# A change to a kernel

A Trainium2 kernel in raw Bass. Each change is traced through the code before it is run; then its result is given, and at the end why.

## The inputs

From the reference program:

~~~python
D_MODEL = 1024
BATCH = 1
SEQ = 256
DEPTH = 1
DEC_BATCH = 1
DEC_SEQ = 1024
PAST_LEN = 256
GRID_W = 64
NA_HEADS = 8
NA_HEAD_DIM = D_MODEL // 16
NA_WIDTH = NA_HEADS * NA_HEAD_DIM
NA_KH = 8
NA_KW = 16
POOL_WINDOWS = (2, 4, 8, 16)
POOL_GROUPS = 4
POOL_WIDTH = D_MODEL // 4
POOL_GROUP_DIM = POOL_WIDTH // POOL_GROUPS
CONV_WIDTH = D_MODEL // 4
CONV_K = 31
N_BRANCH = 3
N_IN = 3 * NA_WIDTH + POOL_WIDTH + 2 * CONV_WIDTH + N_BRANCH * D_MODEL
FFN_HIDDEN = ((8 * D_MODEL + 3 * 256 - 1) // (3 * 256)) * 256
N_MOD = 6
EPS = 1e-6
NEG_INF = -1e30
kernel_name = "hybrid_na_pool_conv_prefix_dit_step"
_drawn_inputs = setup_inputs
def setup_inputs(seed: int = 0) -> dict:
    key = jax.random.key(seed)
    ks = jax.random.split(key, 32)
    def nrm(k, shape, scale):
        return scale * jax.random.normal(k, shape, jnp.float32)
    D = D_MODEL
    kv_shape = (DEC_BATCH, DEPTH, PAST_LEN, NA_HEADS, NA_HEAD_DIM)
    return {
        "x_prompt": nrm(ks[0], (BATCH, SEQ, D), 1.0),
        "x_sample": nrm(ks[1], (DEC_BATCH, DEC_SEQ, D), 1.0),
        "cache_k": nrm(ks[2], kv_shape, 1.0),
        "cache_v": nrm(ks[3], kv_shape, 1.0),
        "c": nrm(ks[4], (DEC_BATCH, D), 1.0),
        "c_ctx": nrm(ks[5], (D,), 1.0),
        "w_mod": nrm(ks[6], (DEPTH, D, N_MOD * D), 0.5 * D ** -0.5),
        "b_mod": nrm(ks[7], (DEPTH, N_MOD * D), 0.02),
        "norm1_g": 1.0 + nrm(ks[8], (DEPTH, D), 0.05),
        "norm2_g": 1.0 + nrm(ks[9], (DEPTH, D), 0.05),
        "w_in": nrm(ks[10], (DEPTH, D, N_IN), D ** -0.5),
        "b_gate": nrm(ks[11], (DEPTH, N_BRANCH * D), 0.02),
        "rpb": nrm(ks[12], (DEPTH, NA_HEADS, 2 * NA_KH - 1, 2 * NA_KW - 1), 0.1),
        "w_oa": nrm(ks[13], (DEPTH, NA_WIDTH, D), NA_WIDTH ** -0.5),
        "w_pool": nrm(ks[14], (DEPTH, POOL_GROUPS, POOL_GROUP_DIM, POOL_GROUP_DIM), POOL_GROUP_DIM ** -0.5),
        "pool_scale": 1.0 + nrm(ks[15], (DEPTH, POOL_WIDTH), 0.05),
        "w_ob": nrm(ks[16], (DEPTH, POOL_WIDTH, D), POOL_WIDTH ** -0.5),
        "w_dw": nrm(ks[17], (DEPTH, CONV_K, CONV_WIDTH), CONV_K ** -0.5),
        "b_dw": nrm(ks[18], (DEPTH, CONV_WIDTH), 0.02),
        "conv_norm_g": 1.0 + nrm(ks[19], (DEPTH, CONV_WIDTH), 0.05),
        "conv_norm_b": nrm(ks[20], (DEPTH, CONV_WIDTH), 0.02),
        "w_oc": nrm(ks[21], (DEPTH, CONV_WIDTH, D), CONV_WIDTH ** -0.5),
        "w_out": nrm(ks[22], (DEPTH, D, D), D ** -0.5),
        "w_gu": nrm(ks[23], (DEPTH, D, 2 * FFN_HIDDEN), D ** -0.5),
        "w_down": nrm(ks[24], (DEPTH, FFN_HIDDEN, D), FFN_HIDDEN ** -0.5),
        "final_g": 1.0 + nrm(ks[25], (D,), 0.05),
    }
def setup_inputs(seed=0):
    import zlib
    import numpy as np
    out = dict(_drawn_inputs(seed))
    spreads = {}
    factors = {'cache_k': 6.071,
     'cache_v': 5.044,
     'norm2_g': 3.706,
     'b_gate': 8.0,
     'rpb': 64.0,
     'pool_scale': 7.856,
     'b_dw': 8.0,
     'conv_norm_g': 8.0,
     'conv_norm_b': 33.991}
    for name, (base, spread) in spreads.items():
        noise = np.random.default_rng([zlib.crc32(name.encode()), seed]).standard_normal(out[name].shape)
        drawn = base * np.exp(spread * noise) if base else spread * noise
        out[name] = __import__('jax').numpy.asarray(drawn.astype(out[name].dtype))
    for name, factor in factors.items():
        out[name] = (out[name] * factor).astype(out[name].dtype)
    return out
~~~

## The kernel

This version passes the check below. Parts that the changes do not touch are left out, as marked.

~~~python
import collections
from contextlib import ExitStack
import numpy as np
import concourse.bass as bass
from concourse import mybir
F32 = mybir.dt.float32
FR = mybir.dt.float32r
ACT = mybir.ActivationFunctionType
ALU = mybir.AluOpType
AX = mybir.AxisListType.X
P = 128
D = 1024
KD = D // P
LAT, CTX, PAST = 1024, 256, 256
T = LAT + CTX
NT = T // P
CHUNKS = ((0, 512), (512, LAT), (LAT, T))
HEADS, DH = 8, 64
NAW = HEADS * DH
KH, KW, GW = 8, 16, 64
# ... lines 21 to 24 left out
HID = 2816
# ... lines 26 to 29 left out
P_COL, A_COL, G_COL, GATE_COL = 3 * NAW, 3 * NAW + PW, 3 * NAW + PW + CW, 3 * NAW + PW + 2 * CW
OFF = {}
# ... lines 32 to 42 left out
SLOTS = 14
WIN = 10
class Ctx:
    pass
def mod_bias(g, a, b, source, done):
    bm = g.cols[:, OFF["b_mod"] + a * KD:OFF["b_mod"] + b * KD]
    g.nc.vector.tensor_tensor(g.mod[:, a * KD:b * KD, :], source.rearrange("p (m j) -> p m j", j=2),
                              bm.rearrange("p (m j) -> p m j", j=1).broadcast_to([P, (b - a) * KD, 2]), ALU.add).then_inc(done, 1)
def mod_gain(g, n, gain, part, done):
    gv = g.cols[:, OFF[gain]:OFF[gain] + KD].rearrange("p (m j) -> p m j", j=1).broadcast_to([P, KD, 2])
    g.nc.vector.scalar_tensor_tensor(g.gain[:, n, :, :], g.mod[:, part * KD:(part + 1) * KD, :], 1.0, gv,
                                     ALU.add, ALU.mult).then_inc(done, 1)
class Pipe:
    def __init__(self, g, ctx):
        nc = g.nc
        sb = lambda name, shape, dt=F32: ctx.enter_context(nc.sbuf_tensor(name, shape, dt))
        sem = lambda name: ctx.enter_context(nc.semaphore(name))
        self.raw = sb("w_raw", [P, KD * P])
        self.hi = sb("w_hi", [P, 2, KD * P], FR)
        self.lo = sb("w_lo", [P, 2, KD * P], FR)
# ... lines 63 to 66 left out
MIX_COLS = ([G_COL, A_COL, G_COL + P, A_COL + P, P_COL, P_COL + P]
            + [2 * NAW + i * P for i in range(4)] + [NAW + i * P for i in range(4)] + [i * P for i in range(4)])
MIX = len(MIX_COLS)
U_V, U_K, U_Q = 6, 10, 14
U_MEAN, U_VAR, U_POOL = 11, 12, 13
RING = 4
# ... lines 73 to 87 left out
JOBS = mixer_jobs()
# ... lines 89 to 94 left out
def products(nc, out, wh, wl, ah, al, k, cols, first, last):
    for part, (w, a) in enumerate(((wh, ah), (wh, al), (wl, ah))):
        mm = nc.tensor.matmul(out, w, a[:, k, cols[0]:cols[1]], start=(first and part == 0), stop=(last and part == 2))
    return mm
# ... lines 99 to 102 left out
def front_engines(g, W, held):
    nc = g.nc
    with ExitStack() as ctx:
# ... lines 106 to 109 left out
        sb = lambda name, shape, dt=F32: ctx.enter_context(nc.sbuf_tensor(name, shape, dt))
# ... lines 111 to 159 left out
        STEPS = 2 * KD
        modp = g.aux[:, 1, 0:2 * 3 * KD]
        banks = g.ps_all[:, 0:4, :]
        RB = g.ps_all[:, 0:3, :].rearrange("p b n -> p (b n)")[:, 0:T]
        rows = g.ps_all[0:2, 4:8, :].rearrange("p b n -> p (b n)")
        mod_cols = g.ps_all[:, 3, 0:4 * KD]
        PAIRS = [(c, f) for c in range(3) for f in range(KD)]
        flip = g.ps_all[:, 4:6, :]
        def token_pieces(a, b):
            return [(a, b, 0 if b <= LAT else 1)]
        def after(n):
            return (d_free if by_vector(JOBS[n]) else a_free), freed(n)
# ... lines 172 to 176 left out
        def sync(sp):
            def load_w(u):
                if u:
                    sp.wait_ge(W.lo_ready, u)
                col = MIX_COLS[u] if u < MIX else GATE_COL + (u - MIX) * D
                sp.dma_start(W.raw[:, :].rearrange("p (k n) -> p k n", n=P), wv[:, :, col:col + P]).then_inc(W.raw_in, 48)
# ... lines 183 to 186 left out
            def load_mod(n):
                if n >= 2:
                    sp.wait_ge(acc_step, STEPS * (n - 1))
# ... lines 190 to 202 left out
            def store_tokens(u):
                sp.wait_ge(tok_ready, turns(u + 1))
                if u >= U_K:
                    col = (u - U_K) * P
                    sp.dma_start(g.d["new_k"][:, col:col + P].rearrange("(t p) n -> p t n", p=P), kt_ctx[:, :, :]).then_inc(tok_stored, 32)
                    return
                col = (u - U_V) * P
                sp.dma_start(g.d["v"][:, col:col + P].rearrange("(t p) n -> p t n", p=P), vt[:, :, :]).then_inc(tok_stored, 16)
                sp.dma_start(g.d["new_v"][:, col:col + P].rearrange("(t p) n -> p t n", p=P), vt[:, 8:10, :]).then_inc(tok_stored, 16)
            sp.dma_start(g.ident[:, :], g.d["ident"]).then_inc(const_in, 16)
            sp.dma_start(g.cols[:, :], g.d["cols"]).then_inc(const_in, 16)
# ... lines 214 to 275 left out
        def tensor(pe):
            def bank(n):
                if n >= RING:
                    pe.wait_ge(*after(n - RING))
                return g.ps_all[:, n % RING, :]
            def unit_chunk(u, c):
# ... lines 282 to 286 left out
                for k in range(KD):
# ... lines 288 to 290 left out
                    mm = products(nc, out[:, 0:b - a], W.hi[:, u % 2, w], W.lo[:, u % 2, w], g.AH, g.AL, k, (a, b), k == 0, k == KD - 1)
                mm.then_inc(done, 1)
            def modulation(n):
                pe.wait_ge(acc_step, STEPS * (n + 1))
# ... lines 295 to 407 left out
        def scalar(act):
            def split(u):
# ... lines 410 to 412 left out
                nc.scalar.activation(W.hi[:, u % 2, :], W.raw[:, :], ACT.Copy).then_inc(W.hi_ready, 1)
            def evacuate(u, c):
                n = JOB["unit", u, c]
                a, b = CHUNKS[c]
                ps = g.ps_all[:, n % RING, :]
# ... lines 418 to 453 left out
            def upper(n):
# ... lines 455 to 458 left out
                else:
# ... lines 460 to 463 left out
                    for p, q, j in token_pieces(a, b):
                        last = nc.scalar.activation(normed[:, n % 3, p - a:q - a], xn[:, f, p:q], ACT.Identity,
                                                    bias=g.mod[:, f, j:j + 1], scale=g.gain[:, 0, f, j:j + 1])
                    last.then_inc(act_scaled, 1)
                    act.wait_ge(act_scaled, n // 2 + 1)
                nc.scalar.activation(g.AH[:, f, a:b], normed[:, n % 3, 0:b - a], ACT.Copy).then_inc(ah_ready, 1)
            act.wait_ge(const_in, 32)
            nc.scalar.activation(g.cs[:, :], g.cols[:, 0:2 * KD], ACT.Silu).then_inc(silu_ready, 1)
# ... lines 472 to 480 left out
            nc.scalar.activation(tok[:, 1, :], tok[:, 0, :], ACT.Sqrt, bias=g.eps[:, 0:1], scale=1.0 / D).then_inc(root_ready, 1)
# ... lines 482 to 488 left out
            for u in range(MIX):
# ... lines 490 to 506 left out
                if u == U_VAR:
                    for c in range(3):
# ... lines 509 to 511 left out
                        nc.scalar.activation(sig[:, a:b], g.ps_all[:, n % RING, 0:b - a], ACT.Sqrt, bias=g.eps[:, 0:1], scale=1.0 / CW).then_inc(a_free, 1)
                if u == U_POOL:
                    for t in range(2):
                        for c in range(3):
# ... lines 516 to 518 left out
                            nc.scalar.activation(ppad[:, t, a:b], g.ps_all[:, n % RING, 0:b - a], ACT.Copy,
                                                 scale=g.cols[:, OFF["pool_scale"] + t:OFF["pool_scale"] + t + 1]).then_inc(a_free, 1)
                    split(u + 2)
                if u == 15:
                    for t in range(2):
                        act.wait_ge(ln_step, 1 + 2 * (t + 1))
                        for n, at in ((LAT, 0), (CTX, CCTX)):
                            x = conv[:, t, at:at + n]
                            nc.scalar.activation(x, x, ACT.Silu, bias=g.cols[:, OFF["cn_b"] + t:OFF["cn_b"] + t + 1],
                                                 scale=g.cols[:, OFF["cn_g"] + t:OFF["cn_g"] + t + 1]).then_inc(silu_ready, 1)
            act.wait_ge(mod_used, NG)
            nc.scalar.activation(g.mod[:, 2 * KD:5 * KD, :], modp.rearrange("p (m j) -> p m j", j=2), ACT.Copy).then_inc(mod_out, 1)
        def vector(dve):
            def lower(u):
                dve.wait_ge(W.hi_ready, u + 1)
                nc.vector.tensor_tensor(W.lo[:, u % 2, :], W.raw[:, :], W.hi[:, u % 2, :].bitcast(F32), ALU.subtract).then_inc(W.lo_ready, 1)
            def modulation(n):
# ... lines 536 to 539 left out
                for k in range(KD):
                    for j in range(2):
# ... lines 542 to 544 left out
                        else:
                            dve.wait_ge(acc_step, STEPS * n + 2 * k + j - 1)
                            nc.vector.scalar_tensor_tensor(acc, w, c, acc, ALU.mult, ALU.add).then_inc(acc_step, 1)
            def glu_out(t):
                for c in range(3):
# ... lines 550 to 552 left out
                    for _, c0, w, tok in [p for p in PIECES if p[0] == c]:
                        at = padded(tok, HALF, HALF + LAT + HALF)
                        last = nc.vector.tensor_tensor(glu[:, t, at:at + w], g.ps_all[:, n % RING, c0:c0 + w], sig[:, tok:tok + w], ALU.mult)
                    last.then_inc(d_free, 1)
            def taps(first, last):
                wd, bd = OFF["w_dw"], OFF["b_dw"]
                for k in range(first, min(last, CONV_K)):
                    for t in range(2):
                        w = g.cols[:, wd + t * CONV_K + k:wd + t * CONV_K + k + 1]
                        if k == 0:
                            nc.vector.tensor_scalar(conv[:, t, :], glu[:, t, 0:CV], w, g.cols[:, bd + t:bd + t + 1], ALU.mult, ALU.add).then_inc(conv_step, 1)
                        else:
                            dve.wait_ge(conv_step, 2 * k + t - 1)
                            nc.vector.scalar_tensor_tensor(conv[:, t, :], glu[:, t, k:k + CV], w, conv[:, t, :], ALU.mult, ALU.add).then_inc(conv_step, 1)
            def window_sum(out, a, b):
                nc.vector.tensor_tensor(out, a, b, ALU.add).then_inc(pool_step, 1)
# ... lines 569 to 585 left out
            def centre():
                for c in range(3):
                    n = JOB["mean", 0, c]
                    dve.wait_ge(done, n + 1)
                    for t in range(2):
                        for _, c0, w, tok in [p for p in PIECES if p[0] == c]:
                            at = padded(tok, 0, CCTX)
                            last = nc.vector.scalar_tensor_tensor(conv[:, t, at:at + w], g.ps_all[:, n % RING, c0:c0 + w], -1.0 / CW, conv[:, t, at:at + w], ALU.mult, ALU.add)
# ... lines 594 to 601 left out
            def late_mod():
                dve.wait_ge(mod_out, 1)
                mod = g.mod[:, 2 * KD:5 * KD, :]
                nc.vector.tensor_tensor(mod, mod, g.cols[:, OFF["b_mod"] + 2 * KD:OFF["b_mod"] + 5 * KD].rearrange("p (m j) -> p m j", j=1).broadcast_to([P, 3 * KD, 2]),
                                        ALU.add).then_inc(mod_step, 1)
                dve.wait_ge(mod_step, 1)
                mod_gain(g, 1, "norm2_g", 4, mod_step)
            def scaled(n):
# ... lines 610 to 613 left out
                for p, q, j in token_pieces(a, b):
                    last = nc.vector.tensor_scalar(normed[:, n % 3, p - a:q - a], xn[:, f, p:q], g.gain[:, 0, f, j:j + 1],
                                                   g.mod[:, f, j:j + 1], ALU.mult, ALU.add)
                last.then_inc(t_ready, 1)
            def rest(n):
# ... lines 619 to 621 left out
                nc.vector.tensor_tensor(g.AL[:, f, a:b], normed[:, n % 3, 0:b - a], g.AH[:, f, a:b].bitcast(F32), ALU.subtract).then_inc(al_ready, 1)
# ... lines 623 to 693 left out
        return Engines(sync, tensor, scalar, vector, gpsimd, ((mod_step, 2), (branch_stored, 16 * 6)), after, signals)
V_PARTS = ((0, 4), (4, 8), (8, 10))
QT = NT
# ... lines 697 to 710 left out
GATES = 3 * KD
BESIDE = 21
TURN, TIMES = 2, 3
STEPS = HEADS * QT
STEPS_END = STEPS + TIMES
UNIT_PIECES = 3 * KD
LEAD = 2 * UNIT_PIECES
def pieces_before(s):
    return LEAD + (BESIDE * UNIT_PIECES - LEAD) * s // STEPS_END
# ... lines 720 to 724 left out
class Gates:
    def __init__(self, g, ctx, W):
        sem = lambda name: ctx.enter_context(g.nc.semaphore(name))
        self.W = W
        self.staged = ctx.enter_context(g.nc.sbuf_tensor("gate_rows", [P, 2, CHUNKS[0][1]], F32))
        self.done, self.free, self.stored = sem("gate_done"), sem("gate_free"), (sem("gate_stored0"), sem("gate_stored1"))
        self.rows = g.nc.dram_tensor("gates", (GATES, P, T), F32, kind="Internal").ap()
def attention_engines(g, G, sem, front):
    nc = g.nc
    W, staged = G.W, G.staged
    g_done, g_free, g_stored = G.done, G.free, G.stored
    with ExitStack() as ctx:
        sb = lambda name, shape, dt=F32: ctx.enter_context(nc.sbuf_tensor(name, shape, dt))
# ... lines 738 to 741 left out
        KA = sb("KA", [P, 2, KW_], FR)
        KB = sb("KB", [P, 2, KW_], FR)
        VV = sb("VV", [P, 2, NT + 2, 2 * DH], FR)
        bias = sb("bias", [P, 2, SLOTS + WIN, GW])
        col_mask = sb("col_mask", [P, GW])
        row_mask = sb("row_mask", [P, WIN])
        prob = sb("prob", [P, 3, PCOLS])
        PT = sb("PT", [P, 2, 7, 2 * P], FR)
# ... lines 750 to 759 stand in the diff
        scored, max_step, max_ready, exp_ready, sum_step, sum_ready, normal = (
            sem("scored"), sem("max_step"), sem("max_ready"), sem("exp_ready"), sem("sum_step"), sem("sum_ready"), sem("normalised"))
        t_done, p_hi, p_lo = (sem("t_done0"), sem("t_done1")), (sem("p_hi0"), sem("p_hi1")), (sem("p_lo0"), sem("p_lo1"))
        times_v, summed_v, olo_ready, out_ready, out_stored = (sem("times_v"), sem("summed_v"), sem("olo_ready"),
                                                               sem("out_ready"), sem("out_stored"))
        NL = LAT // P
        HT = T // 2
        def b0(s):
            return (s // QT) * NL + min(s % QT, NL)
        def chunks_ending(s):
            return [q for q in range(3 * BESIDE) if chunk_step(q) == s]
# ... lines 771 to 776 left out
        def sync(sp):
            def load_w(u):
                sp.wait_ge(W.lo_ready, MIX + u)
                col = GATE_COL + (u % 3) * D + (u // 3) * P
                sp.dma_start(W.raw[:, :].rearrange("p (k n) -> p k n", n=P), wv[:, :, col:col + P]).then_inc(W.raw_in, 48)
# ... lines 782 to 799 left out
            def store_gate(q):
                u, c = q // 3, q % 3
                a, b = CHUNKS[c]
                sp.wait_ge(g_free, q + 1)
                sp.dma_start(G.rows[u, :, a:b], staged[:, q % 2, 0:b - a]).then_inc(g_stored[q % 2], 16)
            def store_out(h, half):
                sp.wait_ge(out_ready, 2 * h + half + 1)
                sp.dma_start(out_rows[h * 64:h * 64 + 64, half * HT:(half + 1) * HT], OT[0:64, half * HT:(half + 1) * HT]).then_inc(out_stored, 16)
            sp.wait_ge(*front.ends[0])
# ... lines 809 to 817 left out
            for s in range(STEPS_END + 1):
# ... lines 819 to 836 left out
                for u in units_freed(s - 3):
                    if 0 < u <= BESIDE - 2:
                        load_w(u + 3)
            store_out(HEADS - 1, 1)
            sp.wait_ge(out_stored, 16 * 2 * HEADS)
            for b in range(2):
                sp.wait_ge(g_stored[b], 16 * ((3 * BESIDE + 1 - b) // 2))
        def tensor(pe):
            def gate_piece(x):
                q, k = x // KD, x % KD
                u, c = q // 3, q % 3
                a, b = CHUNKS[c]
# ... lines 849 to 860 stand in the diff
                b, n = s // QT % 2, s % QT
                if n == 0:
                    pe.wait_ge(q_lo, s // QT + 1)
                    pe.wait_ge(k_lo, s // QT + 1)
                if s:
                    pe.wait_ge(exp_ready, s)
                q = QS[:, b, n * P:(n + 1) * P]
                plan = tile_plan(n)
# ... lines 869 to 881 left out
                        pe.wait_ge(p_lo[bank], b0(s) if bank == 0 else s)
                        for j, _ in bl:
                            mm = nc.tensor.transpose(psT[:, j * P:(j + 1) * P], prob[:, s % 3, j * P:(j + 1) * P], g.ident[:, :])
                        mm.then_inc(t_done[bank], 1)
            def value(s):
                b, n = s // QT % 2, s % QT
                if n == 0:
                    pe.wait_ge(v_lo, s // QT + 1)
# ... lines 890 to 900 stand in the diff
            for s in range(STEPS_END):
                x0, x1 = pieces_before(s), pieces_before(s + 1)
                if s < STEPS:
                    scores(s)
                for x in range(x0, (x0 + x1) // 2):
                    gate_piece(x)
                if 0 <= s - TURN < STEPS:
                    turn(s - TURN)
                for x in range((x0 + x1) // 2, x1):
                    gate_piece(x)
                if 0 <= s - TIMES < STEPS:
                    value(s - TIMES)
        def scalar(act):
            def split(u):
# ... lines 915 to 917 left out
                nc.scalar.activation(W.hi[:, u % 2, :], W.raw[:, :], ACT.Copy).then_inc(W.hi_ready, 1)
            def prepare(what, h):
# ... lines 920 to 924 left out
                    act.wait_ge(q_in, h * 32 + 32)
                    nc.scalar.activation(QS[:, b, :], kq_src[:, 0:T], ACT.Copy, scale=DH ** -0.5).then_inc(q_hi, 1)
                elif what == "v":
                    act.wait_ge(v_in, h * 32 + 32)
                    nc.scalar.activation(VV[:, b, :, 0:DH], vb_src[:, 0:NT + 2, :], ACT.Copy).then_inc(v_hi, 1)
            def gate_out(q):
                u, c = q // 3, q % 3
                n = CHUNKS[c][1] - CHUNKS[c][0]
                act.wait_ge(g_done, q + 1)
# ... lines 934 to 940 stand in the diff
                c = st[:, s % 4, :]
                pr = prob[:, s % 3, :]
                if plan:
                    nc.scalar.activation(pr[:, 0:plan[1]], pr[:, 0:plan[1]], ACT.Exp, bias=c[:, 2:3], accum_out=c[:, 3:4])
                nc.scalar.activation(pr[:, LOCAL:PCOLS], psS[:, LOCAL:PCOLS], ACT.Exp, bias=c[:, 2:3], accum_out=c[:, 4:5]).then_inc(exp_ready, 1)
            def upper(s):
                if s >= 2:
                    act.wait_ge(times_v, s - 1)
                for bank, bl in enumerate(blocks(s % QT)):
                    if bl:
                        act.wait_ge(t_done[bank], (b0(s) if bank == 0 else s) + 1)
                        j0, j1 = bl[0][0], bl[-1][0] + 1
                        nc.scalar.activation(PT[:, s % 2, j0:j1, 0:P], psT[:, j0 * P:j1 * P].rearrange("p (j n) -> p j n", n=P), ACT.Copy).then_inc(p_hi[bank], 1)
            def lower_rows(h, half):
                act.wait_ge(summed_v, h * QT + (half + 1) * (QT // 2))
                if 2 * h + half:
                    act.wait_ge(out_ready, 2 * h + half)
                nc.scalar.activation(OLO[:, :], OT[64:P, half * HT:(half + 1) * HT], ACT.Copy).then_inc(olo_ready, 1)
            split(1)
            act.wait_ge(*front.ends[1])
# ... lines 961 to 967 left out
            for s in range(STEPS_END + 1):
# ... lines 969 to 972 left out
                if s < STEPS:
                    exponential(s)
                if 0 <= s - TURN < STEPS:
                    upper(s - TURN)
                for u in units_freed(s - 1):
                    if 0 < u <= BESIDE - 2:
# ... lines 979 to 991 left out
        def vector(dve):
# ... lines 993 to 998 left out
            def maximum(s):
# ... lines 1000 to 1005 left out
                if not plan:
                    nc.vector.tensor_reduce(c[:, 2:3], psS[:, LOCAL:PCOLS], AX, ALU.max, negate=True).then_inc(max_ready, 1)
# ... lines 1008 to 1011 left out
                nc.vector.tensor_reduce(c[:, 1:2], psS[:, LOCAL:PCOLS], AX, ALU.max).then_inc(max_step, 1)
                nc.vector.tensor_tensor_reduce(prob[:, s % 3, 0:plan[1]], psS[:, 0:plan[1]],
                                               bias[:, b, slot:slot + plan[1] // GW, :].rearrange("p a n -> p (a n)"),
                                               1.0, -3.0e38, ALU.add, ALU.max, c[:, 0:1]).then_inc(max_step, 1)
                dve.wait_ge(max_step, 2 * (b0(s) + 1))
                nc.vector.tensor_scalar(c[:, 2:3], c[:, 0:1], c[:, 1:2], -1.0, ALU.max, ALU.mult).then_inc(max_ready, 1)
            def total(s):
                c = st[:, s % 4, :]
                dve.wait_ge(exp_ready, s + 1)
                if tile_plan(s % QT):
                    nc.vector.tensor_tensor(c[:, 4:5], c[:, 3:4], c[:, 4:5], ALU.add).then_inc(sum_step, 1)
                    dve.wait_ge(sum_step, b0(s) + 1)
                nc.vector.reciprocal(c[:, 5:6], c[:, 4:5]).then_inc(sum_ready, 1)
            def lower(s):
                for bank, bl in enumerate(blocks(s % QT)):
                    if bl:
                        dve.wait_ge(p_hi[bank], (b0(s) if bank == 0 else s) + 1)
                        j0, j1 = bl[0][0], bl[-1][0] + 1
                        nc.vector.tensor_tensor(PT[:, s % 2, j0:j1, P:2 * P], psT[:, j0 * P:j1 * P].rearrange("p (j n) -> p j n", n=P),
                                                PT[:, s % 2, j0:j1, 0:P].bitcast(F32), ALU.subtract).then_inc(p_lo[bank], 1)
            def gather(s):
                h, n = s // QT, s % QT
# ... lines 1034 to 1040 stand in the diff
                nc.vector.tensor_tensor(rows, rows, OLO[:, :], ALU.add).then_inc(out_ready, 1)
            prepare(0)
            for s in range(STEPS_END + 1):
                h, n = s // QT, s % QT
                if s < STEPS:
                    maximum(s)
                if 0 <= s - 1 < STEPS:
                    total(s - 1)
                if 0 <= s - TIMES - 1 < STEPS:
                    gather(s - TIMES - 1)
                if 0 <= s - TURN < STEPS:
# ... lines 1052 to 1059 left out
        def gpsimd(pool):
            def lower(u):
                pool.wait_ge(W.hi_ready, MIX + u + 1)
                nc.gpsimd.tensor_tensor(W.lo[:, u % 2, :], W.raw[:, :], W.hi[:, u % 2, :].bitcast(F32), ALU.subtract).then_inc(W.lo_ready, 1)
            def prepare(what, h):
# ... lines 1065 to 1068 left out
                elif what == "v":
                    pool.wait_ge(v_hi, h + 1)
                    nc.gpsimd.tensor_tensor(VV[:, b, :, DH:2 * DH], vb_src[:, 0:NT + 2, :], VV[:, b, :, 0:DH].bitcast(F32), ALU.subtract).then_inc(v_lo, 1)
                elif what == "b":
                    pool.wait_ge(b_in, h * 32 + 32)
                    nc.gpsimd.tensor_tensor(bias[:, b, 0:SLOTS, :], vb_src[:, :, ::-1],
                                            col_mask[:, :].rearrange("p (a n) -> p a n", a=1).broadcast_to([P, SLOTS, GW]), ALU.add).then_inc(table, 2)
                    pool.wait_ge(table, 2 * h + 2)
                    nc.gpsimd.tensor_tensor(bias[:, b, SLOTS:SLOTS + WIN, :], bias[:, b, KH // 2 - 2:KH // 2 - 2 + WIN, :],
                                            row_mask[:, :].rearrange("p (a n) -> p a n", n=1).broadcast_to([P, WIN, GW]), ALU.add).then_inc(table_ready, 1)
# ... lines 1079 to 1092 left out
            for s in range(STEPS_END):
                h, n = s // QT, s % QT
                if 0 <= s - 1 < STEPS:
                    normalise(s - 1)
                if s == QT:
                    clear(g, front.signals)
                for u in units_freed(s - 1):
                    if 0 < u <= BESIDE - 2:
                        lower(u + 2)
                if h + 1 < HEADS:
                    if n == 1:
                        prepare("k", h + 1)
                    elif n == 3:
                        prepare("b", h + 1)
# ... lines 1107 to 1113 stand in the diff
    rows, width = 2 * KH - 1, 2 * GW - 1
    return bass.AP(tensor=rpb.tensor, offset=rpb.offset + ((2 * i + b) * rows + first) * width,
                   ap=[[1, GW], [width, SLOTS], [1, GW]])
RCH = ((0, 512), (512, LAT), (LAT, T))
FIRST_PASS, SECOND_PASS = (0, 2), (1,)
WIDE = 512
UNITS_WO = GATES + KD
UNITS_FFN = UNITS_WO + KD
# ... lines 1122 to 1132 left out
def rear_jobs():
    jobs = [("gate", u, c) for u in range(BESIDE, GATES) for c in range(3)]
# ... lines 1135 to 1147 left out
SLOTS_OF = {"P1": (0,), "P2": (1,), "P6": (4,), "P5": (5,), "P7": (6,), "P4": (3,), "P3": (7,), "X0": (0, 1), "X1": (2, 3)}
# ... lines 1149 to 1188 left out
READ = {"P2": 0, "P6": 4, "P5": 8, "P3": 12}
# ... lines 1190 to 1221 left out
def rear_engines(g, G, sem, attention):
    nc = g.nc
    W, g_stored = G.W, G.stored
    with ExitStack() as ctx:
        R0 = g.operands_end + 4 * (KD * P) * 5
        at = lambda name, shape, offset, dt=F32: nc.alloc_sbuf_tensor_at(name, shape, dt, offset=R0 + offset)
        ROW = 4 * KD * T
# ... lines 1229 to 1231 left out
        staged = at("last_gates", [P, 2, WIDE], 2 * ROW + 18432)
        X = [at("X0", [P, KD, WIDE], 0), at("X1", [P, KD, WIDE], 16384), at("X2", [P, KD, CTX], 32768)]
# ... lines 1234 to 1300 left out
        Q0, Q1 = 3 * BESIDE, 3 * GATES
        MERGED = 3 * KD
        STEPS = 2 * KD
# ... lines 1304 to 1313 left out
        def bank_of(job):
            return g.ps_all[:, REAR_AT[job] % R_RING, :]
# ... lines 1316 to 1319 left out
        def slot(n):
            ring = (n + 4) % SLOT_RING
            if ring < 4:
                half = slice((ring % 2) * WIDE, (ring % 2 + 1) * WIDE)
                return W.hi[:, ring // 2, half], W.lo[:, ring // 2, half]
# ... lines 1325 to 1358 left out
        def down_bank(name, m):
            if name == "ctx":
                return g.ps_all[:, 4 + m // 2, (m % 2) * CTX:(m % 2 + 1) * CTX]
            return g.ps_all[:, 4 * (ROUND[name] % 2) + m, :]
        def final_bank(job):
            return g.ps_all[:, FINAL_AT[job] % FINAL_RING, :]
# ... lines 1365 to 1400 left out
        def down_split(x, pipe, n):
            if n % 4 in (0, 3):
                both = pipe[:, n % 4 // 3, :].rearrange("p (j n) -> p j n", j=2)
            else:
                both = x[:, 2 * (n % 4) - 2:2 * (n % 4), WIDE:LAT]
            return both if DOWN[n][0] == "ctx" else both[:, 0, :]
        def down_weights(n):
            return down_split(g.AH, W.hi, n), down_split(g.AL, W.lo, n)
        def token_split(n):
            w = chunk(2) if DOWN[n][0] == "ctx" else WIDE
            return g.AH[:, n % 4, 0:w], g.AL[:, n % 4, 0:w]
# ... lines 1412 to 1418 left out
        def weights(u):
# ... lines 1420 to 1422 left out
            return W.hi[:, (MIX + u) % 2, :], W.lo[:, (MIX + u) % 2, :]
# ... lines 1424 to 1429 left out
        def sync(sp):
            def load_w(u):
                sp.wait_ge(W.lo_ready, MIX + u)
                raw8 = W.raw[:, :].rearrange("p (k n) -> p k n", n=P)
                if u < GATES:
                    col = GATE_COL + (u % 3) * D + (u // 3) * P
                    sp.dma_start(raw8, wv[:, :, col:col + P]).then_inc(W.raw_in, 48)
# ... lines 1437 to 1444 left out
                else:
                    side, h = FFN[u - UNITS_FFN]
                    col = h * P + (HID if side == "b" else 0)
                    sp.dma_start(raw8, gu[:, :, col:col + P]).then_inc(W.raw_in, 48)
            def load_down(n):
# ... lines 1450 to 1452 left out
                if n == 0:
                    sp.wait_ge(W.lo_ready, MIX + UNITS_DOWN)
                    sp.wait_ge(acc_step, STEPS * KD)
# ... lines 1456 to 1491 left out
            def load_gates(q):
# ... lines 1493 to 1498 left out
                if i * 3 + 2 >= BESIDE:
# ... lines 1500 to 1503 left out
            def store_gate(q):
# ... lines 1505 to 1507 left out
                sp.dma_start(G.rows[u, :, a:b], staged[:, q % 2, 0:b - a]).then_inc(g_stored[q % 2], 16)
# ... lines 1509 to 1521 left out
            def load_pair(p):
# ... lines 1523 to 1526 left out
                col = (p % 2) * HID + (p // 2 + 1) * 2 * P
                sp.dma_start(w_pair[p % 2][:, :, :], gu[:, :, col:col + 2 * P]).then_inc(pair_in[p % 2], 16)
# ... lines 1529 to 1538 left out
            def load_gate2(n):
                if n:
                    sp.wait_ge(acc_step, STEPS * n)
# ... lines 1542 to 1573 left out
            load_w(BESIDE + 2)
# ... lines 1575 to 1583 left out
            for q in range(Q0 + 3, Q1):
                store_gate(q)
                if q % 3 == 2:
                    load_w(GATES + q // 3 - BESIDE)
# ... lines 1588 to 1666 left out
        def tensor(pe):
# ... lines 1668 to 1676 left out
            def row_product(job, u, c, ready=None):
                a, b = RCH[c]
                hi, lo = weights(u)
                out = bank(job)
                for k in range(KD):
# ... lines 1682 to 1684 left out
                    mm = products(nc, out[:, 0:b - a], hi[:, w], lo[:, w], g.AH, g.AL, k, (a, b), k == 0, k == KD - 1)
                mm.then_inc(done, 1)
            def project(i, c, j):
                a, b = RCH[c]
                _, k0, tiles, _ = PROJ[j]
                hi, lo = weights(GATES + i)
# ... lines 1691 to 1693 left out
                for n, k in enumerate(tiles):
                    w = slice((k0 + n) * P, (k0 + n + 1) * P)
                    mm = products(nc, out[:, 0:b - a], hi[:, w], lo[:, w], BH, BL, k, (a, b), n == 0, n == len(tiles) - 1)
# ... lines 1697 to 1728 left out
            operands = {"P1": (g.AH, g.AL, 0, 0), "P2": (g.AH, g.AL, 4, 0), "P6": (g.AH, g.AL, 0, WIDE), "P3": (g.AH, g.AL, 4, WIDE),
# ... lines 1730 to 1737 left out
            def quarter_product(p, name):
                out = g.ps_all[:, product_bank(p, name), :]
# ... lines 1740 to 1746 left out
                if name[0] == "X":
                    n = int(name[1])
                    for half in range(2):
                        hi, lo = slot(8 * p + SLOTS_OF[name][half])
                        for k in range(4):
                            w = slice(k * P, (k + 1) * P)
                            mm = products(nc, out[:, n * CTX:(n + 1) * CTX], hi[:, w], lo[:, w], g.AH, g.AL, 4 * half + k, (LAT, T),
                                          half == 0 and k == 0, half == 1 and k == 3)
                else:
                    hi, lo = slot(8 * p + SLOTS_OF[name][0])
                    ah, al, k0, a = operands[name]
                    for k in range(4):
                        w = slice(k * P, (k + 1) * P)
                        mm = products(nc, out, hi[:, w], lo[:, w], ah, al, k0 + k, (a, a + WIDE), k == 0, k == 3)
                mm.then_inc(prod_done, 1)
            def gate2_products(n):
                if n == 0:
                    pe.wait_ge(*released(last_ring_job(MOD_BANK)))
                pe.wait_ge(acc_step, STEPS * (n + 1))
# ... lines 1766 to 1779 left out
            def down_group(n):
                name, k = DOWN[n]
                hi, lo = down_weights(n)
# ... lines 1783 to 1898 left out
        def scalar(act):
# ... lines 1900 to 1907 left out
            def gate_out(q):
# ... lines 1909 to 1913 left out
                col = OFF["b_gate"] + (u % 3) * KD + u // 3
                nc.scalar.activation(staged[:, q % 2, 0:n], bank_of(job)[:, 0:n], ACT.Identity, bias=g.cols[:, col:col + 1]).then_inc(a_free, 1)
# ... lines 1916 to 1920 left out
            def upper(q):
                a, b = RCH[q % 3]
                act.wait_ge(mixed, q + 1)
                nc.scalar.activation(g.AH[:, q // 3, a:b], rows[:, q % 3, 0:b - a], ACT.Copy).then_inc(m_hi, 1)
# ... lines 1925 to 1935 left out
            def roots(job, first, count):
                act.wait_ge(*finished(job))
                nc.scalar.activation(tok[:, 0, first:first + count], bank_of(job)[:, 0:count], ACT.Sqrt, bias=g.eps[:, 0:1], scale=1.0 / D).then_inc(s_free, 1)
            def final_roots(c):
# ... lines 1940 to 1942 left out
                nc.scalar.activation(tok[:, 0, first:first + count], final_bank(job)[:, 0:count], ACT.Sqrt, bias=g.eps[:, 0:1], scale=1.0 / D).then_inc(fs_free, 1)
            def normed_upper(n):
# ... lines 1945 to 1947 left out
                nc.scalar.activation(g.AH[:, f, a:b], X[c][:, f, :], ACT.Copy).then_inc(ah_ready, 1)
# ... lines 1949 to 1961 left out
            def t2_upper(k):
                nc.scalar.activation(g.AH[:, k, WIDE:LAT], T2[:, k, :], ACT.Copy).then_inc(t2_hi, 1)
# ... lines 1964 to 1993 left out
            def copy_product(p):
# ... lines 1995 to 2002 left out
                nc.scalar.activation(temp[TEMP["11"][side]][:, :], g.ps_all[:, product_bank(p, "P1"), :], ACT.Copy).then_inc(copied, 1)
            def gate_quarter(i, name):
                p = 2 * i
                x = temp[TEMP[name][0]][:, :]
                if name == "ctx":
# ... lines 2008 to 2010 left out
                    nc.scalar.activation(x, g.ps_all[:, product_bank(p, "X0"), :], ACT.Silu).then_inc(q_ready, 1)
# ... lines 2012 to 2105 left out
            for p in range(PAIRS_FFN):
# ... lines 2107 to 2130 left out
                if p == KD:
                    act.wait_ge(gate2_done, KD)
                    nc.scalar.activation(g.mod[:, 5 * KD:6 * KD, :], g.ps_all[:, MOD_BANK, 0:2 * KD].rearrange("p (m j) -> p m j", j=2), ACT.Copy).then_inc(gate2_out, 1)
# ... lines 2134 to 2164 left out
        def gpsimd(pool):
            def lower(u):
                pool.wait_ge(W.hi_ready, MIX + u + 1)
                hi, lo = weights(u)
                nc.gpsimd.tensor_tensor(lo, W.raw[:, :], hi.bitcast(F32), ALU.subtract).then_inc(W.lo_ready, 1)
            def lower_total(q):
                a, b = RCH[q % 3]
                pool.wait_ge(m_hi, q + 1)
                nc.gpsimd.tensor_tensor(g.AL[:, q // 3, a:b], rows[:, q % 3, 0:b - a], g.AH[:, q // 3, a:b].bitcast(F32), ALU.subtract).then_inc(m_lo, 1)
            def add_square(m, c):
# ... lines 2175 to 2179 left out
                nc.gpsimd.tensor_tensor(sumsq[:, a:b], sumsq[:, a:b], sq[:, n % 3, 0:b - a], ALU.add).then_inc(added, 1)
            def lower_slot(n):
                p, idx = divmod(n, 8)
                pool.wait_ge(s_hi, n + 1)
                hi, lo = slot(n)
                nc.gpsimd.tensor_tensor(tiles4(lo), in_pair(p, idx), tiles4(hi.bitcast(F32)), ALU.subtract).then_inc(s_lo, 1)
# ... lines 2186 to 2212 left out
        def vector(dve):
            def mix(q):
# ... lines 2215 to 2218 left out
                for j, (_, _, _, branch) in enumerate(PROJ):
# ... lines 2220 to 2222 left out
                    if j == 1:
                        dve.wait_ge(*released(job))
                        nc.vector.scalar_tensor_tensor(x[1], x[1], 1.0, x[2], ALU.mult, ALU.add).then_inc(step, 1)
# ... lines 2226 to 2299 left out
            def add(p, name):
# ... lines 2301 to 2380 left out
            def lower_pair(n):
                hi, lo = down_weights(n)
                dve.wait_ge(W.hi_ready, MIX + UNITS_DOWN + n + 1)
                difference(lo, weight_operand(n), hi.bitcast(F32), -1).then_inc(W.lo_ready, 1)
                hi, lo = token_split(n)
# ... lines 2386 to 2582 left out
def phase_middle(g):
    nc = g.nc
    g.operands_end = nc.sbuf_base
    with ExitStack() as ctx:
        sem = lambda name: ctx.enter_context(nc.semaphore(name))
        W = Pipe(g, ctx)
        g.tok_stored = sem("tok_stored")
        with ExitStack() as held:
            front = front_engines(g, W, held)
            G = Gates(g, ctx, W)
# ... lines 2593 to 2624 left out
def build(nc, arrays, phases=9, scratch_kind="Internal"):
# ... lines 2626 to 2632 left out
    with ExitStack() as ctx:
        sb = lambda name, shape, dt=F32: ctx.enter_context(nc.sbuf_tensor(name, shape, dt))
        g.cols = sb("cols", [P, NCOLS])
# ... lines 2636 to 2641 left out
        g.AH = sb("AH", [P, KD, T], FR)
        g.AL = sb("AL", [P, KD, T], FR)
        g.ps_all = ctx.enter_context(nc.psum_tensor("ps_all", [P, 8, 512], F32))
# ... lines 2645 to 2651 left out
def lay_out(i):
    both = np.stack([columns(i["c"][0]), columns(i["c_ctx"])], axis=2).reshape(P, 2 * KD)
# ... lines 2654 to 2693 left out
~~~

## The check

Each version is built for the chip and then run in the instruction-level simulator with its race detector on. The run must end, and the outputs must be finite and agree with the reference within bounds. A version can fail by a data race, a semaphore race, a deadlock, NaN or inf, wrong values, a read of memory that it has not written, or a refusal by the build. The simulator fills memory that was never written with NaN and refuses most reads of bytes that still belong to an earlier tile. The race detector takes semaphore waits and drains, with what follows from them, as order. Queue order serves between TensorE's matmuls and transposes, except in the row-tile case below; on another engine it does not order a compute instruction's write after an earlier compute instruction's read, whatever the distance. It also counts as data races, when nothing orders them, two engines on one PSUM bank and 32-partition quadrant, reads included; two matmuls from different row tiles of one tiling mode into one bank and quadrant; and two Pool instructions in which different Q7 cores both read or both write the same 16 partitions, the cores being counted from each operand's start partition. A wait on an engine's compute instruction covers its earlier compute instructions. Most reads of SBUF or PSUM bytes last written under another tensor's name are refused, padding included.

## Change 1, to the kernel above

~~~diff
--- before.py
+++ after.py
@@ -750,10 +750,10 @@
         OT = sb("OT", [P, T])
         OLO = sb("OLO", [64, T // 2])
         st = sb("softmax_cols", [P, 4, 6])
-        psG = g.ps_all[:, 0:3, :]
+        psG = g.ps_all[:, 0:2, :]
         psS = g.ps_all[:, 3:5, :].rearrange("p b n -> p (b n)")
         psT = g.ps_all[:, 5:7, :].rearrange("p b n -> p (b n)")
-        psV = g.ps_all[:, 7, :]
+        psV = (g.ps_all[:, 2, :], g.ps_all[:, 7, :])
         q_in, k_in, v_in, b_in, mask_in = sem("q_in"), sem("k_in"), sem("v_in"), sem("b_in"), sem("mask_in")
         q_hi, q_lo, k_hi, k_lo, v_hi, v_lo = sem("q_hi"), sem("q_lo"), sem("k_hi"), sem("k_lo"), sem("v_hi"), sem("v_lo")
         table, table_ready = sem("bias_table"), sem("bias_ready")
@@ -849,12 +849,12 @@
                 if k == 0:
                     if c == 0:
                         pe.wait_ge(W.lo_ready, MIX + u + 1)
-                    if u:
-                        pe.wait_ge(g_free, q - 2)
+                    if q >= 2:
+                        pe.wait_ge(g_free, q - 1)
                     else:
-                        pe.wait_ge(*front.after([n for n in range(len(JOBS)) if n % RING == c][-1]))
+                        pe.wait_ge(*front.after([n for n in range(len(JOBS)) if n % RING == q][-1]))
                 w = slice(k * P, (k + 1) * P)
-                mm = products(nc, psG[:, c, 0:b - a], W.hi[:, u % 2, w], W.lo[:, u % 2, w], g.AH, g.AL, k, (a, b), k == 0, k == KD - 1)
+                mm = products(nc, psG[:, q % 2, 0:b - a], W.hi[:, u % 2, w], W.lo[:, u % 2, w], g.AH, g.AL, k, (a, b), k == 0, k == KD - 1)
                 if k == KD - 1:
                     mm.then_inc(g_done, 1)
             def scores(s):
@@ -890,11 +890,11 @@
                 if n < NL:
                     pe.wait_ge(p_lo[0], b0(s) + 1)
                 pe.wait_ge(p_lo[1], s + 1)
-                if s:
-                    pe.wait_ge(summed_v, s)
+                if s >= 2:
+                    pe.wait_ge(summed_v, s - 1)
                 both = sum(blocks(n), [])
                 for m, (j, v) in enumerate(both):
-                    mm = nc.tensor.matmul(psV[:, 0:2 * P], VV[:, b, v, :], PT[:, s % 2, j, :], start=(m == 0), stop=(m == len(both) - 1))
+                    mm = nc.tensor.matmul(psV[s % 2][:, 0:2 * P], VV[:, b, v, :], PT[:, s % 2, j, :], start=(m == 0), stop=(m == len(both) - 1))
                 mm.then_inc(times_v, 1)
             for x in range(LEAD):
                 gate_piece(x)
@@ -934,7 +934,7 @@
                 if q >= 2:
                     act.wait_ge(g_stored[q % 2], 16 * (q // 2))
                 col = OFF["b_gate"] + (u % 3) * KD + u // 3
-                nc.scalar.activation(staged[:, q % 2, 0:n], psG[:, c, 0:n], ACT.Identity, bias=g.cols[:, col:col + 1]).then_inc(g_free, 1)
+                nc.scalar.activation(staged[:, q % 2, 0:n], psG[:, q % 2, 0:n], ACT.Identity, bias=g.cols[:, col:col + 1]).then_inc(g_free, 1)
             def exponential(s):
                 plan = tile_plan(s % QT)
                 act.wait_ge(max_ready, s + 1)
@@ -1034,7 +1034,7 @@
                 dve.wait_ge(times_v, s + 1)
                 if h and n % (QT // 2) == 0:
                     dve.wait_ge(out_stored, 16 * (2 * (h - 1) + n // (QT // 2) + 1))
-                nc.vector.tensor_reduce(OT[:, n * P:(n + 1) * P], psV[:, 0:2 * P].rearrange("p (a q) -> p q a", a=2), AX, ALU.add).then_inc(summed_v, 1)
+                nc.vector.tensor_reduce(OT[:, n * P:(n + 1) * P], psV[s % 2][:, 0:2 * P].rearrange("p (a q) -> p q a", a=2), AX, ALU.add).then_inc(summed_v, 1)
             def add_rows(h, half):
                 rows = OT[0:64, half * HT:(half + 1) * HT]
                 dve.wait_ge(olo_ready, 2 * h + half + 1)
@@ -1107,7 +1107,7 @@
                     elif n == 7:
                         prepare("v", h + 1)
         return Engines(sync, tensor, scalar, vector, gpsimd,
-                       [(g_free, 3 * BESIDE - 2 + c) for c in range(3)] + [(exp_ready, STEPS)] * 2
+                       [(g_free, 3 * BESIDE), (g_free, 3 * BESIDE - 1), (summed_v, STEPS)] + [(exp_ready, STEPS)] * 2
                        + [(p_lo[0], HEADS * NL), (p_lo[1], STEPS), (summed_v, STEPS)])
 def rpb_window(g, i, b, first):
     rpb = g.d["rpb"]
~~~

### Trace

1. The diff, hunk by hunk.
 - Views: `psG` shrinks from banks 0-2 to banks 0-1. `psV` becomes a pair, bank 2 and bank 7. `psS` (3-4) and `psT` (5-6) stay.
 - `gate_piece`: the bank goes from `c` to `q % 2`. The wait becomes `g_free >= q - 1` for q >= 2, and the front wait stays for q = 0 and 1.
 - `value`: the bank is chosen by `s % 2`, and the wait becomes `summed_v >= s - 1` for s >= 2.
 - `gate_out`: reads `psG[:, q % 2, 0:n]`.
 - `gather`: reads `psV[s % 2]`.
 - Ends list: banks 0, 1 and 2 become `(g_free, 63)`, `(g_free, 62)`, `(summed_v, 80)`.

2. Shapes. Bank 2 as `g.ps_all[:, 2, :]` is [128, 512] fp32. The `0:2 * P` slice is 256 columns, inside one bank. `psG[:, q % 2, 0:b - a]` has at most 512 columns. Both readers are ScalarE and VectorE, which may read PSUM. No SBUF is added.

3. Gate bank counts. `gate_out(q)` is the only printed increment of `g_free`, so it brings the value to q + 1.
 - q = 2 writes bank 0 after `g_free >= 1`, that is after `gate_out(0)`.
 - q = 31 writes bank 1 after `g_free >= 30`, `gate_out(29)`, the previous user of bank 1.
 - q = 62 waits for 61, `gate_out(60)`, bank 0.
 The RAW side is `act.wait_ge(g_done, q + 1)`, one increment per chunk at k == 7. Write and read use the same parity, so no reader meets a matmul in its bank.

4. Front handover for q = 0, 1. The comprehension selects the last front job with `n % RING == q`, bank q, the same jobs as before for c = 0 and 1. Bank 0 and bank 1 are covered.

5. Bank 2 lost its front wait: q = 2 used to issue it. Does anything order `value(0)`, now the first attention write of bank 2, behind the last front read there? `value(0)` waits `p_lo[0] >= 1` and `p_lo[1] >= 1`. Those come from VectorE's `lower(0)`, issued after all of VectorE's front program, and a wait on an engine's compute instruction covers its earlier compute instructions. `lower(0)` itself waits on `p_hi`, raised by ScalarE's `upper(0)`, which follows ScalarE's front program. Whichever of `d_free` and `a_free` the last bank-2 job used, its reader is covered. The front matmuls are on TensorE, where queue order serves. Closed by `pe.wait_ge(p_lo[1], s + 1)` and the wait on `p_hi` behind it.

6. Value banks. `gather(s)` brings `summed_v` to s + 1.
 - s = 0 uses bank 2, s = 1 uses bank 7. Bank 7 has no summed_v wait at s = 1, but its earlier front readers are covered by the same `p_lo` argument.
 - s = 2 uses bank 2 and waits `summed_v >= 1`, `gather(0)`.
 - s = 41 waits 40, `gather(39)`, bank 7.
 - s = 79 waits 78, `gather(77)`, bank 7.
 `gather(s)` waits `times_v >= s + 1` and reads the same parity. While `gather(s - 1)` runs on one bank, `value(s)` writes the other. `start=(m == 0)` clears bits of its own bank only, as the Trainium skill's PSUM page gives the zero region, and no other group lives in banks 2 or 7. No conflict.

7. Did anything depend on the stricter `summed_v >= s`? PT slot `s % 2` is rewritten by `upper(s)` behind `times_v >= s - 1`, that is `value(s - 2)`, which is independent of summed_v. Its low half is written after `p_hi`, hence after the same wait. OT is written and reduced by VectorE, and `lower_rows` has its own `summed_v` wait. The softmax columns are held by `max_ready`, `exp_ready` and the turn chain. For QS, KA, VV the guards stand partly in left-out lines, and none printed names the removed order.

8. Could the tighter gate ring deadlock? Before, chunk q needed `gate_out(q - 3)`; now it needs `gate_out(q - 2)`. `pieces_before` gives 48 + 456*s//83, so 5 or 6 pieces a step. Suppose chunk q ends in step e. The first piece of chunk q + 2 is 9 pieces after the last piece of q. Step e has at most 6 pieces and the first half of step e + 1 at most 3, so indices 0 to 8 counted from the start of step e lie before `turn(e - 1)`. Index 9 or more lies in the second half or later. So chunk q + 2 always begins after `scores(e + 1)` and `turn(e - 1)` were issued. The ScalarE loop runs to `STEPS_END + 1`, one more than TensorE's, which fits `gate_out(q)` in iteration e + 1; its call is left out. Placed before `exponential(e + 1)` or after `upper(e - 1)`, what ScalarE needs from TensorE up to there is already issued: scores(e + 1), turn(e - 1), and `times_v >= e - 2`, from value(e - 3) in step e. No cycle in steady state.

9. The lead. TensorE issues 48 pieces, q = 0 to 5, before `scores(0)`. The old code needed `gate_out(0..2)` by then; the new code needs `gate_out(3)` as well (q = 5 waits for 4). The old need already puts the first three calls ahead of `exponential(0)`, which waits through `maximum(0)` on `scores(0)`. The call for q = 3 is in lines left out. All six lead chunks end before step 0, so a rule by `chunks_ending` gives them one step and issues them together, but that rule is not printed. This stays as a residual doubt, not a finding.

10. The staging chain. `gate_out(q)` waits `g_stored[q % 2] >= 16 * (q // 2)`, the store of q - 2. For q = 3 that is `store_gate(1)`, which waits `g_free >= 2`, met by `gate_out(1)`. Old lead code already needed `gate_out(2)` with `store_gate(0)`. The placement of the SP calls is left out; the need moves one chunk sooner, about one and a half steps, with the stored chunk two behind.

11. Ends for the rear. Bank 0's last gate chunk is q = 62, `g_free >= 63` = `3 * BESIDE`. Bank 1's is q = 61, `g_free >= 62`. Bank 2's last value is s = 78, read by `gather(78)`; `summed_v >= 80` covers it. The list still has eight entries in bank order: two gate, one value, two exp, two p_lo, one value. `gather(79)` comes in VectorE's iteration 83, before its rear program, and needs only attention's own `times_v`, so rear TensorE waiting on it makes no cycle. `summed_v` at 80 was already a rear wait for bank 7, and `g_free` at 63 was already one for bank 2, so no new semaphore value appears. The front's semaphores are cleared at the printed `if s == QT: clear(g, front.signals)`; the body of `clear` is left out.

12. Weighing. Every bank pairing, count and end value agrees. The riskiest new access is `value(0)` writing bank 2 without a front wait, closed by `p_lo` from VectorE and, behind it, `p_hi` from ScalarE. What is left is a possible deadlock if the unseen placement of lead `gate_out` or `store_gate` calls were tight; the half-step count speaks against it. The forecast is a pass.

Verdict before the run: it passes the check (chance of passing: 88 in 100).

### Result

The version passed the check. It also gave the right result on a Trainium2 chip.

## Why change 1 passed

A near version failed with a data race:

~~~text
PsumBankConflict: PSUM bank conflict (core 0): DVE READ(ps_all) and the earlier PE WRITE(ps_all) both use PSUM bank 7, partitions 0-31, and nothing orders them: the earlier instruction is PE instruction #1838 and engine DVE is only synchronized with PE instructions through #1807.
Prior Instruction I-3590 :  PE Matmult out=[dt.float32@ps_all_set+3840:[[4096, 128], [1, 256]]] in=[dt.float32r@PT_set+3328:[[3584, 128], [1, 256]], dt.float32r@VV_set+1408:[[3072, 128], [1, 128]]] start_tensor_calc=False stop_tensor_calc=True tile_size=(128, 128) tile_position=(0, 0)  update:S[times_v]++1
[cut]
~~~

From that version to this one:

~~~diff
--- before.py
+++ after.py
@@ -751,8 +751,8 @@
         OLO = sb("OLO", [64, T // 2])
         st = sb("softmax_cols", [P, 4, 6])
-        psG = g.ps_all[:, 0:3, :]
+        psG = g.ps_all[:, 0:2, :]
         psS = g.ps_all[:, 3:5, :].rearrange("p b n -> p (b n)")
         psT = g.ps_all[:, 5:7, :].rearrange("p b n -> p (b n)")
-        psV = g.ps_all[:, 7, :]
+        psV = (g.ps_all[:, 2, :], g.ps_all[:, 7, :])
         q_in, k_in, v_in, b_in, mask_in = sem("q_in"), sem("k_in"), sem("v_in"), sem("b_in"), sem("mask_in")
         q_hi, q_lo, k_hi, k_lo, v_hi, v_lo = sem("q_hi"), sem("q_lo"), sem("k_hi"), sem("k_lo"), sem("v_hi"), sem("v_lo")
@@ -850,10 +850,10 @@
                     if c == 0:
                         pe.wait_ge(W.lo_ready, MIX + u + 1)
-                    if u:
-                        pe.wait_ge(g_free, q - 2)
+                    if q >= 2:
+                        pe.wait_ge(g_free, q - 1)
                     else:
-                        pe.wait_ge(*front.after([n for n in range(len(JOBS)) if n % RING == c][-1]))
+                        pe.wait_ge(*front.after([n for n in range(len(JOBS)) if n % RING == q][-1]))
                 w = slice(k * P, (k + 1) * P)
-                mm = products(nc, psG[:, c, 0:b - a], W.hi[:, u % 2, w], W.lo[:, u % 2, w], g.AH, g.AL, k, (a, b), k == 0, k == KD - 1)
+                mm = products(nc, psG[:, q % 2, 0:b - a], W.hi[:, u % 2, w], W.lo[:, u % 2, w], g.AH, g.AL, k, (a, b), k == 0, k == KD - 1)
                 if k == KD - 1:
                     mm.then_inc(g_done, 1)
@@ -895,5 +895,5 @@
                 both = sum(blocks(n), [])
                 for m, (j, v) in enumerate(both):
-                    mm = nc.tensor.matmul(psV[:, s % 2 * 2 * P:(s % 2 + 1) * 2 * P], VV[:, b, v, :], PT[:, s % 2, j, :], start=(m == 0), stop=(m == len(both) - 1))
+                    mm = nc.tensor.matmul(psV[s % 2][:, 0:2 * P], VV[:, b, v, :], PT[:, s % 2, j, :], start=(m == 0), stop=(m == len(both) - 1))
                 mm.then_inc(times_v, 1)
             for x in range(LEAD):
@@ -935,5 +935,5 @@
                     act.wait_ge(g_stored[q % 2], 16 * (q // 2))
                 col = OFF["b_gate"] + (u % 3) * KD + u // 3
-                nc.scalar.activation(staged[:, q % 2, 0:n], psG[:, c, 0:n], ACT.Identity, bias=g.cols[:, col:col + 1]).then_inc(g_free, 1)
+                nc.scalar.activation(staged[:, q % 2, 0:n], psG[:, q % 2, 0:n], ACT.Identity, bias=g.cols[:, col:col + 1]).then_inc(g_free, 1)
             def exponential(s):
                 plan = tile_plan(s % QT)
@@ -1035,5 +1035,5 @@
                 if h and n % (QT // 2) == 0:
                     dve.wait_ge(out_stored, 16 * (2 * (h - 1) + n // (QT // 2) + 1))
-                nc.vector.tensor_reduce(OT[:, n * P:(n + 1) * P], psV[:, s % 2 * 2 * P:(s % 2 + 1) * 2 * P].rearrange("p (a q) -> p q a", a=2), AX, ALU.add).then_inc(summed_v, 1)
+                nc.vector.tensor_reduce(OT[:, n * P:(n + 1) * P], psV[s % 2][:, 0:2 * P].rearrange("p (a q) -> p q a", a=2), AX, ALU.add).then_inc(summed_v, 1)
             def add_rows(h, half):
                 rows = OT[0:64, half * HT:(half + 1) * HT]
@@ -1108,5 +1108,5 @@
                         prepare("v", h + 1)
         return Engines(sync, tensor, scalar, vector, gpsimd,
-                       [(g_free, 3 * BESIDE - 2 + c) for c in range(3)] + [(exp_ready, STEPS)] * 2
+                       [(g_free, 3 * BESIDE), (g_free, 3 * BESIDE - 1), (summed_v, STEPS)] + [(exp_ready, STEPS)] * 2
                        + [(p_lo[0], HEADS * NL), (p_lo[1], STEPS), (summed_v, STEPS)])
 def rpb_window(g, i, b, first):
~~~

It could most easily have broken where the summed_v wait drops to `s - 1`, which lets `value(s)` write while `gather(s - 1)` reads. The line that keeps this legal is `psV = (g.ps_all[:, 2, :], g.ps_all[:, 7, :])`, indexed by `psV[s % 2]` in both places: the two run in different banks, and the reuse two steps later is held by `pe.wait_ge(summed_v, s - 1)`.

The near version kept both halves in bank 7. Its message names a matmul at `ps_all_set+3840`, which is 7 × 512 + 256: the upper half, so an odd s. It increments `times_v`. The DVE read is not named; it is likely the `gather` of the step before, on the lower half. Disjoint columns do not help. The deciding rule, stated by the check, the message and the Trainium skill's PSUM page alike, goes by bank and 32-partition quadrant.

Bank 2 is free because the gate chunks now use `psG[:, q % 2, ...]` with `pe.wait_ge(g_free, q - 1)`, so chunk q waits for `gate_out(q - 2)`. The first `value` in bank 2 follows `lower(0)` through `p_lo`. At the handover, `(summed_v, STEPS)` covers bank 2, `3 * BESIDE` bank 0 and `3 * BESIDE - 1` bank 1.

The trace in hindsight. The forecast was right. Step 6 decided it, with step 3 for the gate banks and step 5 for bank 2's first use. Recounted: 456 pieces over 83 steps give 5 or 6 a step; chunk q + 2 starts 9 pieces after the last of q; s = 79 waits for 78, `gather(77)`; the ends list has eight entries.

Steps 9 and 10 rested on left-out calls of `gate_out` and `store_gate`. The pass settles that no deadlock arises in the simulator there, and the chip run also finished with the right result. Step 7's doubt on QS, KA and VV is settled as far as the race detector reports.

To carry over. When a PSUM accumulator is double-buffered so that a matmul may run beside the read of the previous result, check that the two buffers lie in different banks, not in two halves of one. If a bank is taken from another ring for this, recount that ring's waits and the handover waits bank by bank.
